# A change to a kernel

A Trainium2 kernel in Tile for eight cores. Each change is traced through the code before it is run; then its result is given, and at the end why.

## The reference

~~~python
import jax, jax.numpy as jnp
from jax import lax
import numpy as np
D_MODEL = 2048
BATCH = 1
SEQ = 256
DEPTH = 1
CHUNK = 64
Q_BLOCK = 128
MIX_WIDTH = D_MODEL
EPS = 1e-6
MLA_HEADS = 8
MLA_Q_LORA = 512
MLA_KV_LORA = 256
MLA_NOPE = 128
MLA_ROPE = 64
MLA_V = 128
ROPE_BASE = 10000.0
SB_HEADS = 8
SB_DIM = 64
FOX_HEADS = 8
FOX_DIM = 64
IN_SIZES = (MLA_Q_LORA, MLA_KV_LORA, MLA_ROPE, 3 * SB_HEADS * SB_DIM, 3 * FOX_HEADS * FOX_DIM, FOX_HEADS)
IN_WIDTH = MLA_Q_LORA + MLA_KV_LORA + MLA_ROPE + 3 * SB_HEADS * SB_DIM + 3 * FOX_HEADS * FOX_DIM + FOX_HEADS
OUT_SIZES = (MLA_HEADS * MLA_V, SB_HEADS * SB_DIM, FOX_HEADS * FOX_DIM)
D_FF = 4 * D_MODEL
kernel_name = 'hybrid_mla_stickbreak_fox_block'
def rms_norm(x, g):
    xf = x.astype(jnp.float32)
    y = xf * lax.rsqrt(jnp.mean(xf * xf, axis=-1, keepdims=True) + EPS)
    return (y * g.astype(jnp.float32)).astype(x.dtype)
def split_sizes(p, sizes):
    idx, acc = [], 0
    for s in sizes[:-1]:
        acc += s
        idx.append(acc)
    return jnp.split(p, idx, axis=-1)
def rope_tables(seq_len, dim):
    pos = jnp.arange(seq_len, dtype=jnp.float32)
    inv = ROPE_BASE ** (-jnp.arange(0, dim, 2, dtype=jnp.float32) / dim)
    ang = pos[:, None] * inv[None, :]
    return jnp.cos(ang), jnp.sin(ang)
def apply_rope(x, cos, sin):
    x1, x2 = jnp.split(x.astype(jnp.float32), 2, axis=-1)
    return jnp.concatenate([x1 * cos - x2 * sin, x2 * cos + x1 * sin], axis=-1).astype(x.dtype)
def head_rms_norm(o, g):
    B, S, H, d = o.shape
    return rms_norm(o, g.reshape(H, d)).reshape(B, S, H * d)
def mla_attention(q_nope, q_rope, k_nope, k_rope, v):
    S = q_nope.shape[1]
    scale = (MLA_NOPE + MLA_ROPE) ** -0.5
    outs = []
    for i in range(S // Q_BLOCK):
        q0, q1 = i * Q_BLOCK, (i + 1) * Q_BLOCK
        s = (jnp.einsum('bqhd,bkhd->bhqk', q_nope[:, q0:q1], k_nope[:, :q1])
             + jnp.einsum('bqhd,bkd->bhqk', q_rope[:, q0:q1], k_rope[:, :q1])).astype(jnp.float32) * scale
        t_pos = jnp.arange(q0, q1)[:, None]
        s_pos = jnp.arange(q1)[None, :]
        allowed = s_pos < (t_pos // CHUNK + 1) * CHUNK
        p = jax.nn.softmax(jnp.where(allowed, s, -jnp.inf), axis=-1)
        outs.append(jnp.einsum('bhqk,bkhd->bqhd', p.astype(v.dtype), v[:, :q1]))
    return jnp.concatenate(outs, axis=1)
def stick_breaking_attention(q, k, v):
    S, d = q.shape[1], q.shape[3]
    scale = d ** -0.5
    outs = []
    for i in range(S // Q_BLOCK):
        q0, q1 = i * Q_BLOCK, (i + 1) * Q_BLOCK
        z = jnp.einsum('bqhd,bkhd->bhqk', q[:, q0:q1], k[:, :q1]).astype(jnp.float32) * scale
        t_pos = jnp.arange(q0, q1)[:, None]
        s_pos = jnp.arange(q1)[None, :]
        strict = s_pos < t_pos
        log_keep = jnp.where(strict, jax.nn.log_sigmoid(-z), 0.0)
        log_stick = lax.cumsum(log_keep, axis=3, reverse=True) - log_keep
        a = jnp.where(strict, jnp.exp(jax.nn.log_sigmoid(z) + log_stick), 0.0)
        outs.append(jnp.einsum('bhqk,bkhd->bqhd', a.astype(v.dtype), v[:, :q1]))
    return jnp.concatenate(outs, axis=1)
def forgetting_attention(q, k, v, log_f):
    S, d = q.shape[1], q.shape[3]
    scale = d ** -0.5
    F = jnp.swapaxes(jnp.cumsum(log_f, axis=1), 1, 2)
    outs = []
    for i in range(S // Q_BLOCK):
        q0, q1 = i * Q_BLOCK, (i + 1) * Q_BLOCK
        s = jnp.einsum('bqhd,bkhd->bhqk', q[:, q0:q1], k[:, :q1]).astype(jnp.float32) * scale
        s = s + F[:, :, q0:q1, None] - F[:, :, None, :q1]
        t_pos = jnp.arange(q0, q1)[:, None]
        s_pos = jnp.arange(q1)[None, :]
        p = jax.nn.softmax(jnp.where(s_pos <= t_pos, s, -jnp.inf), axis=-1)
        outs.append(jnp.einsum('bhqk,bkhd->bqhd', p.astype(v.dtype), v[:, :q1]))
    return jnp.concatenate(outs, axis=1)
def setup_float32(seed: int = 0) -> dict:
    key = jax.random.key(0)
    ks = jax.random.split(key, 20)
    n = jax.random.normal
    f32 = jnp.float32
    L, D = DEPTH, D_MODEL
    return {
        'x': n(ks[0], (BATCH, SEQ, D), f32),
        'c': n(ks[1], (BATCH, D), f32),
        'w_ada': n(ks[2], (L, D, 6 * D), f32) * (0.5 * D ** -0.5),
        'b_ada': n(ks[3], (L, 6 * D), f32) * 0.01,
        'norm_mix': 1.0 + 0.02 * n(ks[4], (L, D), f32),
        'w_in': n(ks[5], (L, D, IN_WIDTH), f32) * D ** -0.5,
        'q_norm': 1.0 + 0.02 * n(ks[6], (L, MLA_Q_LORA), f32),
        'w_uq': n(ks[7], (L, MLA_Q_LORA, MLA_HEADS * (MLA_NOPE + MLA_ROPE)), f32) * MLA_Q_LORA ** -0.5,
        'kv_norm': 1.0 + 0.02 * n(ks[8], (L, MLA_KV_LORA), f32),
        'w_ukv': n(ks[9], (L, MLA_KV_LORA, MLA_HEADS * (MLA_NOPE + MLA_V)), f32) * MLA_KV_LORA ** -0.5,
        'b_forget': 0.1 * n(ks[10], (L, FOX_HEADS), f32),
        'out_norm': 1.0 + 0.02 * n(ks[11], (L, MIX_WIDTH), f32),
        'w_out': n(ks[12], (L, MIX_WIDTH, D), f32) * MIX_WIDTH ** -0.5,
        'norm_ffn': 1.0 + 0.02 * n(ks[13], (L, D), f32),
        'w_ff1': n(ks[14], (L, D, D_FF), f32) * D ** -0.5,
        'w_ff2': n(ks[15], (L, D_FF, D), f32) * D_FF ** -0.5,
        'final_norm': 1.0 + 0.02 * n(ks[16], (D,), f32),
    }
def reference_float32(x, c, w_ada, b_ada, norm_mix, w_in, q_norm, w_uq, kv_norm, w_ukv, b_forget,
              out_norm, w_out, norm_ffn, w_ff1, w_ff2, final_norm):
    B, S, _ = x.shape
    cos, sin = rope_tables(S, MLA_ROPE)
    c_act = jax.nn.silu(c)
    for l in range(DEPTH):
        mod = c_act @ w_ada[l] + b_ada[l]
        sh_a, sc_a, g_a, sh_m, sc_m, g_m = [m[:, None, :] for m in jnp.split(mod, 6, axis=-1)]
        h = rms_norm(x, norm_mix[l]) * (1.0 + sc_a) + sh_a
        p = h @ w_in[l]
        p_cq, p_ckv, p_kr, p_sb, p_fox, p_f = split_sizes(p, IN_SIZES)
        q = (rms_norm(p_cq, q_norm[l]) @ w_uq[l]).reshape(B, S, MLA_HEADS, MLA_NOPE + MLA_ROPE)
        kv = (rms_norm(p_ckv, kv_norm[l]) @ w_ukv[l]).reshape(B, S, MLA_HEADS, MLA_NOPE + MLA_V)
        q_nope = q[..., :MLA_NOPE]
        q_rope = apply_rope(q[..., MLA_NOPE:], cos[None, :, None, :], sin[None, :, None, :])
        k_nope, v_mla = kv[..., :MLA_NOPE], kv[..., MLA_NOPE:]
        k_rope = apply_rope(p_kr, cos[None], sin[None])
        o_mla = mla_attention(q_nope, q_rope, k_nope, k_rope, v_mla)
        q_sb, k_sb, v_sb = [t.reshape(B, S, SB_HEADS, SB_DIM) for t in jnp.split(p_sb, 3, axis=-1)]
        o_sb = stick_breaking_attention(q_sb, k_sb, v_sb)
        q_fx, k_fx, v_fx = [t.reshape(B, S, FOX_HEADS, FOX_DIM) for t in jnp.split(p_fox, 3, axis=-1)]
        log_f = jax.nn.log_sigmoid((p_f + b_forget[l]).astype(jnp.float32))
        o_fx = forgetting_attention(q_fx, k_fx, v_fx, log_f)
        g_mla, g_sb, g_fx = split_sizes(out_norm[l], OUT_SIZES)
        o = jnp.concatenate([head_rms_norm(o_mla, g_mla), head_rms_norm(o_sb, g_sb),
                             head_rms_norm(o_fx, g_fx)], axis=-1)
        x = x + g_a * (o @ w_out[l])
        h = rms_norm(x, norm_ffn[l]) * (1.0 + sc_m) + sh_m
        x = x + g_m * (jnp.square(jax.nn.relu(h @ w_ff1[l])) @ w_ff2[l])
    return rms_norm(x, final_norm)
_drawn_inputs = setup_float32
def setup_float32(seed=0):
    import zlib
    import numpy as np
    out = dict(_drawn_inputs(seed))
    spreads = {}
    factors = {'b_ada': 2.997,
     'norm_mix': 8.0,
     'q_norm': 8.0,
     'kv_norm': 8.0,
     'b_forget': 8.0,
     'out_norm': 21.845,
     'norm_ffn': 16.76,
     'final_norm': 24.563}
    for name, (base, spread) in spreads.items():
        noise = np.random.default_rng([zlib.crc32(name.encode()), seed]).standard_normal(out[name].shape)
        drawn = base * np.exp(spread * noise) if base else spread * noise
        out[name] = __import__('jax').numpy.asarray(drawn.astype(out[name].dtype))
    for name, factor in factors.items():
        out[name] = (out[name] * factor).astype(out[name].dtype)
    return out
def setup_inputs():
    return {k: jnp.asarray(v).astype(jnp.bfloat16) for k, v in setup_float32(0).items()}
def reference(**inputs):
    out = reference_float32(**{k: v.astype(jnp.float32) for k, v in inputs.items()})
    return jax.tree.map(lambda v: v.astype(jnp.bfloat16), out)
~~~

## The kernel

This version passes the check below. Parts that the changes do not touch are left out, as marked.

~~~python
from contextlib import ExitStack
import numpy as np
import concourse.bass as bass
import concourse.tile as tile
from concourse import mybir
CORES = ("core_a", "core_b", "hbm")
BF = mybir.dt.bfloat16
F16 = mybir.dt.float16
F32 = mybir.dt.float32
ACT = mybir.ActivationFunctionType
OP = mybir.AluOpType
AX = mybir.AxisListType
ET = mybir.EngineType
EPS = 1e-6
NEG = -1e30
def input_shard_spec():
    return {
        "w_uq": (None, None, CORES),
        "w_ukv": (None, None, CORES),
        "w_out": (None, None, CORES),
        "norm_mix": (None, CORES),
        "norm_ffn": (None, CORES),
        "w_ff1": (None, None, CORES),
        "w_ff2": (None, CORES, None),
        "final_norm": (CORES,),
        "b_forget": (None, CORES),
    }
def rope_table():
    pos = np.arange(256, dtype=np.float32)
    inv = np.float32(10000.0) ** (-np.arange(0, 64, 2, dtype=np.float32) / np.float32(64))
    ang = pos[:, None] * inv[None, :].astype(np.float32)
    c, s = np.cos(ang).T, np.sin(ang).T
    return np.concatenate([np.tile(c, (2, 1)), np.tile(s, (2, 1))], axis=1).astype(np.float16)
def gate_rows():
    m = np.zeros((8, 128), np.float16)
    m[np.arange(8), 120 + np.arange(8)] = 1.0
    return m
def kernel(tc: tile.TileContext, ins: dict, outs: list) -> None:
    nc = tc.nc
    out = outs[0]
    V, S, G, T = nc.vector, nc.scalar, nc.gpsimd, nc.tensor
    table = nc.inline_tensor(rope_table())
    gates = nc.inline_tensor(gate_rows())
    def mm(o, lhsT, rhs, start, stop):
        return T.matmul(o, lhsT, rhs, start=start, stop=stop, skip_group_check=True)
    with ExitStack() as late:
# ... lines 47 to 49 left out
        def sb(shape, dt, name):
            return sp.tile(shape, dt, name=name, tag=name)
        early = tc.sbuf_pool(name="early", bufs=1)
        ep = early.__enter__()
        def eb(shape, dt, name, tag=None, bufs=1):
            return ep.tile(shape, dt, name=name, tag=tag or name, bufs=bufs)
        def acc(name, shape=(128, 512), dt=F32):
            return pp.tile(list(shape), dt, name=name, tag="acc")
        def tmp(name, shape=(128, 512), dt=F32):
            return pp.tile(list(shape), dt, name=name, tag="tmp")
        S.preload_act_table_set("natural_log_exp_and_others")
        cb = sb([128, 16], BF, "cb")
        S.dma_start(out=cb[:], in_=ins["c"][0].rearrange("(p k) -> p k", k=16))
        wukv = sb([128, 2, 256], BF, "wukv")
        S.dma_start(out=wukv[:], in_=ins["w_ukv"][0].rearrange("(k p) n -> p k n", p=128))
# ... lines 65 to 69 left out
        def after(d, i):
            tc.add_manual_dep(d.ins, i.ins.name,
                              mybir.DependencyInfo(mybir.DependencyClass.Sync, mybir.DependencyReason.DATA),
                              reason="keeps the DMA queues free for an exchange")
        def ld(o, i, depth=4, hold=None):
            d = nc.sync.dma_start(out=o, in_=i)
            if len(chain) >= depth:
                after(d, chain[-depth])
            if hold is not None:
                after(d, hold)
            chain.append(d)
            return d
        xo = sb([128, 2, 256], BF, "xo")
        nc.sync.dma_start(out=xo[:], in_=ins["x"][0].rearrange("(t p) n -> p t n", p=128)[:, :, bass.ds(pid * 256, 256)])
        wada = ins["w_ada"][0].rearrange("(p k) n -> p k n", k=16)
        def ada_tile(blk):
            return eb([128, 16, 256], BF, f"wa{blk}", tag="wa", bufs=4)
        def ada_load(blk, k0=0, k1=16, step=4, **kw):
            for k in range(k0, k1, step):
                ld(wa[blk][:, k:k + step, :], wada[:, k:k + step, bass.ds(pid * 256 + blk * 2048, 256)], **kw)
        wa = {b: ada_tile(b) for b in (1, 0)}
# ... lines 91 to 94 left out
        S.dma_start(out=vr[0:2, :], in_=ins["norm_mix"][0].rearrange("(k p) -> k p", p=128))
        for k0, k1 in ((0, 8), (8, 13), (13, 16)):
            for b in (1, 0):
                ada_load(b, k0, k1, k1 - k0, depth=99)
        win = ins["w_in"][0].rearrange("(r j p) n -> p j r n", p=128, j=2)
        wm = eb([128, 2, 8, 128], BF, "wm")
        for j in range(2):
            ld(wm[:, j, :, :], win[:, j, :, bass.ds(pid * 128 + ((pid + 1) >> 3) * 2888, 128)], depth=99)
        w3 = eb([128, 2, 8, 384], BF, "w3")
        wuq = sb([128, 4, 192], BF, "wuq")
        gsel = sb([128, 1], F16, "gsel")
        vr2 = sb([4, 128], BF, "vr2")
        gr = sb([8, 128], BF, "gr")
        V.memset(gr[:], 1.0)
        bfg = sb([128, 1], BF, "bfg")
        cs = sb([64, 512], F16, "cs")
        wo = sb([128, 16, 256], BF, "wo")
        w1 = sb([128, 8, 2, 1024], BF, "w1")
        w1src = ins["w_ff1"][0].rearrange("(r j p) n -> p r j n", p=128, j=2)
        w2a = sb([128, 8, 1024], BF, "w2a")
        w2src = ins["w_ff2"][0].rearrange("(k p) n -> p k n", p=128)
        def w2_load(dst, n):
            for k in (0, 2, 4, 6):
                ld(dst[:, k:k + 2, (n % 2) * 512:(n % 2) * 512 + 512], w2src[:, k:k + 2, n * 512:(n + 1) * 512])
        def w3_load(j, hold):
            for r0 in (0, 4):
                ld(w3[:, j, r0:r0 + 4, :], win[:, j, r0:r0 + 4, bass.ds(pid * 384 + 832, 384)], hold=hold)
                hold = None
        def loads_attention(hold):
            ld(wuq[:], ins["w_uq"][0].rearrange("(k p) n -> p k n", p=128), hold=hold)
            nc.sync.dma_start(out=cs[:], in_=table[:, :])
            wa[2] = ada_tile(2)
            ada_load(2, 0, 8)
        def wo_load(b, hold=None):
            if b:
                ld(wo[b * 64 - 64:b * 64, 8:16, :],
                   ins["w_out"][0, 512 + b * 512:1024 + b * 512, :].rearrange("(r p) n -> p r n", p=64), hold=hold)
                return
            for r0 in (0, 4):
                ld(wo[:, r0:r0 + 4, :], ins["w_out"][0, r0 * 128:r0 * 128 + 512, :].rearrange("(r p) n -> p r n", p=128))
        def loads_rest(hold):
            ada_load(2, 8, 12, hold=hold)
            ada_load(2, 12, 16)
            wo_load(0)
            wa[4] = ada_tile(4)
            ada_load(4)
            wo_load(1)
            wa[3] = ada_tile(3)
        def w1_load(j, rs, hold=None):
            for r in rs:
                ld(w1[:, r, j, :], w1src[:, r, j, :], hold=hold)
                hold = None
        def loads_ffn(hold):
            w1_load(0, range(2, 8), hold)
            w1_load(1, range(8))
            w2_load(w2a, 0)
            w2_load(w2a, 1)
        def select(t, pat, base, mul, op, f):
            G.affine_select(out=t, in_=t, pattern=pat, compare_op=op, fill=f, base=base, channel_multiplier=mul)
        def const(shape, dt, name, fill, sel=()):
            t = sb(shape, dt, name)
            G.memset(t[:], fill)
            for a in sel:
                select(t[:], *a)
            return t
        a2s = sb([128, 8, 256], F16, "a2s")
        V.memset(a2s[:], 0.0)
        eps = sb([128, 1], F32, "eps")
# ... lines 163 to 167 left out
        ident = const([128, 128], BF, "ident", 1.0, [([[-1, 128]], 0, 1, OP.is_equal, 0.0)])
# ... lines 169 to 172 left out
        pg = sb([128, 8, 256], F16, "pg")
        ssp_all = sb([8, 256], F32, "ssp_all")
# ... lines 175 to 184 left out
        with tc.collective(replica_groups=[list(range(8))], sems=17, shared_outs=[t[:] for t in shared]) as cc:
            sems = list(cc.sems)
            def send(dst, src, repeat=None, rearrange=None):
                sem = sems.pop(0)
                inc = cc.remote_dma_broadcast_einops(dst, src, remote_sem=sem, repeat=repeat, rearrange=rearrange)
                cc.wait_inc(sem, inc, acquire=[dst])
            GATHER = "R p f -> S p R f"
            SCATTER = "R p S f -> S p R f"
# ... lines 193 to 200 left out
            mcaus = const([128, 128], BF, "mcaus", 0.0, [([[-1, 128]], 0, 1, OP.is_ge, NEG)])
            mchunk = const([128, 128], BF, "mchunk", 0.0)
            G.memset(mchunk[0:64, 64:128], NEG)
            mstrict = const([128, 128], BF, "mstrict", 0.0, [([[1, 128]], 0, -1, OP.is_gt, NEG)])
            nrev = const([128, 128], BF, "nrev", -1.0, [([[-1, 128]], 0, 1, OP.is_ge, 0.0)])
            ptri = sb([128, 256], F16, "ptri")
            G.memset(ptri[:], 1.0)
            select(ptri[:, 0:128], [[1, 128]], 0, -1, OP.is_ge, 0.0)
            rot = const([64, 64], BF, "rot", 0.0, [([[-1, 64]], 32, 1, OP.not_equal, 1.0),
                                                  ([[-1, 64]], -32, 1, OP.not_equal, -1.0)])
            fold = const([128, 64], BF, "fold", 0.0)
            for base in (0, 64):
                select(fold[:], [[-1, 64]], -base, 1, OP.not_equal, 1.0)
            blk = const([128, 128], BF, "blk", 0.0)
            G.memset(blk[0:64, 0:64], 1.0)
            G.memset(blk[64:128, 64:128], 1.0)
            ones8 = const([8, 128], F32, "ones8", 1.0)
            fones = const([128, 128], BF, "fones", 1.0)
            G.memset(fones[:, 0:64], 0.0)
            epsb = const([128, 1], F32, "epsb", EPS)
            G.memset(epsb[64:128, :], 0.0)
            tsel = sb([8, 130], F32, "tsel")
            G.memset(tsel[:], 0.0)
            G.memset(tsel[0:4, 0:1], 0.5)
            G.memset(tsel[0:6, 1:130], 1.0)
            G.memset(tsel[0:4, 1:130], 0.0)
            vb = const([128, 4, 128], BF, "vb", 0.0)
            ce = sb([128, 16], F32, "ce")
            S.activation(ce[:], cb[:], ACT.Exp, scale=-1.0)
            V.tensor_scalar_add(ce[:], ce[:], 1.0)
            V.reciprocal(ce[:], ce[:])
            ca = sb([128, 16], F16, "ca")
            V.tensor_mul(ca[:], ce[:], cb[:])
            mps = acc("mps")
            def mod_steps(k0, k1):
                for k in range(k0, k1):
                    for j in range(4):
                        mm(mps[:, j:j + 1], wa[1 - j // 2][:, k, (j % 2) * 128:(j % 2) * 128 + 128], ca[:, k:k + 1],
                           k == 0 and j == 0, k == 15)
# ... lines 240 to 266 left out
            def bcol(b):
                return vc[:, 2 + b:14:6]
# ... lines 269 to 278 left out
            for j in range(2):
                ho = sb([128, 256], F16, f"ho{j}")
                last = V.tensor_scalar(ho[:], xsT[:, j, :], modc[:, j:j + 1], modc[:, 2 + j:3 + j], op0=OP.mult, op1=OP.add)
                send(h_all[j][:], ho[:], repeat=GATHER)
            w3_load(0, last)
            w3_load(1, None)
            warm = tmp("warm")
            for i in range(15):
                mm(warm[:, 0:256], ident16[:], a2s[:, 0, :], i == 0, i == 14)
            vtg = tmp("vtg", (128, 1024), BF)
            T.transpose(vtg[:, 0:8], gr[:], ident[0:8, 0:8])
            gc = sb([128, 8], F32, "gc")
            V.tensor_copy(gc[:], vtg[:, 0:8])
# ... lines 292 to 301 left out
            KS = [(j, r) for j in range(2) for r in range(8)]
# ... lines 303 to 313 left out
            def p3_step(k, i):
                j, r = KS[k]
                if i < 2:
                    mm(p3[i][:, 0:256], w3[:, j, r, i * 128:(i + 1) * 128], h_all[j][:, r, :], k == 0, k == 15)
                    return
                for t in range(2):
                    mm(p3[2 + t][:, 0:128], w3[:, j, r, 256:384], h_all[j][:, r, t * 128:(t + 1) * 128], k == 0, k == 15)
            for k in range(12):
                if k == 2:
                    sst = tmp("sst")
                    mm(sst[0:1, 0:256], ones[:, 0:1], sqp[:], True, True)
                    sso = sb([1, 256], F32, "sso")
                    S.copy(sso[:], sst[0:1, 0:256])
                    send(ssp_all[:], sso[:], repeat="R p f -> S (R p) f")
                for i in range(3):
                    p3_step(k, i)
            for i in range(3):
                for k in range(12, 16):
                    p3_step(k, i)
            wuqr = sb([128, 4, 64], BF, "wuqr")
            G.tensor_scalar(wuqr[:, :, 0:32], wuq[:, :, 160:192], -1.0, None, op0=OP.mult)
            G.tensor_copy(wuqr[:, :, 32:64], wuq[:, :, 128:160])
            def put(eng, pid_e, i, half):
                rows = slice(64 * half, 64 * half + 64)
                dst = a2s[rows, bass.ds((pid_e * 6 + 2 * i + half) & 7, 1), :]
                return (V.tensor_copy if eng is V else S.copy)(dst, p3[i][rows, 0:256].unsqueeze(1))
            v0, v1 = put(V, pid_v, 0, 0), put(V, pid_v, 0, 1)
            s0, s1 = put(S, pid_s, 1, 0), put(S, pid_s, 1, 1)
            def put2(eng, pid_e, t, half):
                rows = slice(64 * half, 64 * half + 64)
                dst = a2s[rows, bass.ds((pid_e * 6 + 4 + half) & 7, 1), t * 128:(t + 1) * 128]
                return (V.tensor_copy if eng is V else S.copy)(dst, p3[2 + t][rows, 0:128].unsqueeze(1))
            v2, v3_ = put2(V, pid_v, 0, 0), put2(V, pid_v, 0, 1)
            s2, s3_ = put2(S, pid_s, 1, 0), put2(S, pid_s, 1, 1)
            by = ((v0, 0, 0), (v1, 1, 0), (s0, 0, 1), (s1, 1, 1), (v2, 0, 2), (v3_, 1, 2), (s2, 0, 3), (s3_, 1, 3))
            for n, (a, h, x) in enumerate(by):
                for b, g, y in by[:n]:
                    if h == g and (a.ins.engine != b.ins.engine):
                        tc.declare_no_dep(a.ins, b.ins, reason="six different slots")
            last = s2
            send(a2r[:], a2s[:], rearrange=SCATTER)
            loads_rest(last)
            st = tmp("st")
            gt = acc("gt")
            r1 = tmp("r1", (64, 512))
            r2 = tmp("r2", (64, 512))
            kps = acc("kps")
            qps = acc("qps")
            vps = acc("vps")
            for t in range(2):
                mm(gt[:, t:t + 1], pg[:, 7, t * 128:(t + 1) * 128], gsel[:], t == 0, True)
            for k in range(4):
                mm(r1[:, 0:256], wuq[:, k, 128:192], pg[:, k, :], k == 0, k == 3)
            mm(st[:, 256:512], tsel[:, 2:130], ssp_all[:], True, True)
            for k in range(4):
                mm(r2[:, 0:256], wuqr[:, k, :], pg[:, k, :], k == 0, k == 3)
            mm(r2[:, 256:512], rot[:], pg[0:64, 6, :], False, True)
            for k in range(2):
                mm(kps[:, 0:256], wukv[:, k, 0:128], pg[:, 4 + k, :], k == 0, k == 1)
            for k in range(4):
                mm(qps[:, 0:256], wuq[:, k, 0:128], pg[:, k, :], k == 0, k == 3)
            fx = sb([128, 2], F32, "fx")
            V.tensor_scalar(fx[:], gt[:, 0:2], -64.0, nbf[:], op0=OP.mult, op1=OP.add)
            fa = sb([128, 2], F32, "fa")
            S.activation(fa[:], fx[:], ACT.Abs)
            S.activation(fa[:], fa[:], ACT.Exp, scale=-1.0)
            S.activation(fa[:], fa[:], ACT.Ln, bias=one1[:])
            rkb = sb([128, 256], F32, "rkb")
            S.activation(rkb[:], st[:, 256:512], ACT.Ln, scale=4096.0 / 256, bias=eps[:])
            S.activation(rkb[:], rkb[:], ACT.Exp, scale=-0.5)
            ra = sb([64, 2, 256], F16, "ra")
            rb = sb([64, 2, 256], F16, "rb")
            rr = sb([64, 2, 256], F16, "rr")
            V.tensor_mul(ra[:, 0, :], r1[:, 0:256], cs[:, 0:256])
            V.tensor_mul(ra[:, 1, :], pg[0:64, 6, :], cs[:, 0:256])
            lf = sb([128, 2], F32, "lf")
            V.scalar_tensor_tensor(out=lf[:], in0=fx[:], scalar=0.0, in1=fa[:], op0=OP.max, op1=OP.add)
            lfh = sb([128, 2, 2], F16, "lfh")
            V.tensor_copy(lfh[:, 0, :], lf[:])
            V.tensor_sub(lfh[:, 1, :], lf[:], lfh[:, 0, :])
            V.tensor_mul(rb[:], r2[:].rearrange("p (a n) -> p a n", a=2), cs[:, 256:512].unsqueeze(1).to_broadcast([64, 2, 256]))
            qnT = sb([128, 256], F16, "qnT")
            S.copy(qnT[:], qps[:, 0:256])
            def got(t, p):
                e = ((p + 2) >> 3, (p >> 2) + 1, (((p + 6) >> 3) & 1) + 2)[t % 3]
                return a2r[:, bass.ds(e + 4 * (t // 3), 1), :].squeeze(1)
            q3 = [sb([128, 256], F16, f"q3{i}") for i in range(2)]
            k3 = [sb([128, 256], F16, f"k3{i}") for i in range(2)]
            v3 = [sb([128, 256], F16, f"v3{i}") for i in range(2)]
            V.tensor_add(rr[:], ra[:], rb[:])
            knT = sb([128, 256], F16, "knT")
            V.tensor_mul(knT[:], kps[:, 0:256], rkb[:])
            V.tensor_scalar(k3[0][:], got(1, pid_v), 32.0, None, op0=OP.mult)
            V.tensor_scalar(q3[0][:], got(0, pid_v), 16.0, None, op0=OP.mult)
            V.tensor_scalar(k3[1][:], got(4, pid_v), 32.0, None, op0=OP.mult)
            V.tensor_scalar(q3[1][:], got(3, pid_v), 16.0, None, op0=OP.mult)
            for i in range(2):
                G.tensor_copy(v3[i][:], got(3 * i + 2, pid_g))
            TILES = ((0, 128), (128, 256))
            fs = tmp("fs")
            for t, (lo, n) in enumerate(TILES):
                mm(fs[:, lo + n - 128:lo + n], ident[:], mcaus[:], t == 0, False)
            for i in range(2):
                f0, f1 = (lfh[:, i, t:t + 1].to_broadcast([128, 128]) for t in range(2))
                mm(fs[:, 0:128], f0, ptri[:, 0:128], False, False)
                mm(fs[:, 128:384], f0, ptri[:], False, False)
                mm(fs[:, 256:384], f1, ptri[:, 0:128], False, False)
            for t in range(2):
                mm(st[:, 2 * t:2 * t + 2], ssp_all[:, t * 128:(t + 1) * 128], tsel[:, 0:2], False, True)
            for t in range(2):
                for k in range(2):
                    mm(vps[:, t * 128:(t + 1) * 128], pg[:, 4 + k, t * 128:(t + 1) * 128], wukv[:, k, 128:256], k == 0 and t == 0, k == 1)
            rc = sb([128, 4], F32, "rc")
            S.activation(rc[:], st[:, 0:4], ACT.Ln, scale=4096.0 / 256, bias=eps[:])
            S.activation(rc[:], rc[:], ACT.Exp, scale=-0.5)
            z = tmp("z")
            ms_ = tmp("msc")
            for t, (lo, n) in enumerate(TILES):
                mm(z[:, 256 * t:256 * t + 128], ident[:], mstrict[:], t == 0, False)
                mm(ms_[:, lo + n - 128:lo + n], ident[:], mchunk[:], t == 0, False)
            mm(z[:, 0:256], k3[0][:, 0:128], q3[0][:], False, False)
            mm(z[:, 256:384], k3[0][:, 128:256], q3[0][:, 128:256], False, False)
            for t, (lo, n) in enumerate(TILES):
                qs = slice(t * 128, (t + 1) * 128)
                mm(ms_[:, lo:lo + n], rr[:, 0, qs], rr[:, 1, 0:n], False, False)
                mm(ms_[:, lo:lo + n], qnT[:, qs], knT[:, 0:n], False, True)
            for t, (lo, n) in enumerate(TILES):
                mm(fs[:, lo:lo + n], q3[1][:, t * 128:(t + 1) * 128], k3[1][:, 0:n], False, True)
            vtp2 = tmp("vtp2", (128, 1024), BF)
            T.transpose(vtp2[:, 0:4], vr2[:], ident[0:4, 0:4])
            vtok = acc("vtok", (128, 8, 64))
            for i in range(2):
                for t in range(2):
                    mm(vtok[:, 2 * i + t, :], v3[i][:, t * 128:(t + 1) * 128], fold[:], i + t == 0, True)
            qsc = sb([128, 2], F32, "qsc")
            V.tensor_scalar(qsc[:], rc[:, 0:4:2], float(4096 * 192.0 ** -0.5), None, op0=OP.mult)
            vsc = sb([128, 4], F32, "vsc")
            V.tensor_scalar(vsc[:], rc[:], 64.0, None, op0=OP.mult)
            vm = sb([128, 2, 128], BF, "vm")
            vc2 = sb([128, 4], F32, "vc2")
            def sm_max(sc, scale, name):
                mx = sb([128, 2], F32, name + "mx")
                for t, (lo, n) in enumerate(TILES):
                    V.reduce_max(mx[:, t:t + 1], sc[:, lo:lo + n], axis=AX.X)
                if scale is None:
                    V.tensor_scalar(mx[:], mx[:], -1.0, None, op0=OP.mult)
                else:
                    V.scalar_tensor_tensor(out=mx[:], in0=mx[:], scalar=-1.0, in1=scale[:], op0=OP.mult, op1=OP.mult)
                return mx
            def sm_exp(sc, mx, scale, name):
                pb = sb([128, 384], BF, name + "pb")
                for t, (lo, n) in enumerate(TILES):
                    S.activation(pb[:, lo:lo + n], sc[:, lo:lo + n], ACT.Exp, bias=mx[:, t:t + 1],
                                 scale=1.0 if scale is None else scale[:, t:t + 1])
                return pb
            def sm_t(pb, name):
                pt = tmp(name + "pt", (128, 1024), BF)
                for i in range(3):
                    T.transpose(pt[:, i * 128:(i + 1) * 128], pb[:, i * 128:(i + 1) * 128], ident[:])
                pT = sb([128, 384], BF, name + "pT")
                V.tensor_copy(pT[:], pt[:, 0:384])
                return pT
            last_op = [None]
            def weigh(o, v, w, first, final):
                mm(o[:, 0:256], v(0), w[:, 0:256], first, False)
                mm(o[:, 128:256], v(1), w[:, 256:384], False, final)
            def head_stat(o, l, onesm, name):
                so = sb([128, 256], BF, name + "so")
                S.square(so[:], o[:, 0:256])
                l2 = sb([128, 256], BF, name + "l2")
                rl = sb([128, 256], BF, name + "rl")
                V.tensor_scalar(rl[:], l[:, 0:256], EPS ** 0.5, None, op0=OP.mult)
                V.tensor_mul(l2[:], rl[:], rl[:])
                mm(o[:, 256:512], onesm[:], l2[:], False, False)
                mm(o[:, 256:512], onesm[:], so[:], False, True)
            def head_norm(o, n, gcol, name, **kw):
                rn = sb([128, 256], F32, name + "rn")
                S.activation(rn[:], o[:, 256:512], ACT.Ln, scale=1.0 / n, **kw)
                S.activation(rn[:], rn[:], ACT.Exp, scale=-0.5)
                oT = sb([128, 256], BF, name + "oT")
                last_op[0] = V.scalar_tensor_tensor(out=oT[:], in0=o[:, 0:256], scalar=gcol, in1=rn[:], op0=OP.mult, op1=OP.mult)
                return oT
            ze = sb([128, 384], F32, "ze")
            S.activation(ze[:], z[:, 0:384], ACT.Abs)
            S.activation(ze[:], ze[:], ACT.Exp, scale=-1.0)
            S.activation(ze[:], ze[:], ACT.Ln, bias=one1[:])
            mmx = sm_max(ms_, qsc, "m")
            mpb = sm_exp(ms_, mmx, qsc, "m")
            fmx = sm_max(fs, None, "f")
            fpb = sm_exp(fs, fmx, None, "f")
            for t in range(2):
                V.tensor_scalar(vm[:, t, :], vps[:, t * 128:(t + 1) * 128], vsc[:, 2 * t + 1:2 * t + 2], None, op0=OP.mult)
            spb = sb([128, 384], BF, "spb")
            V.scalar_tensor_tensor(out=spb[:], in0=z[:, 0:384], scalar=0.0, in1=ze[:], op0=OP.max, op1=OP.add)
            mp2 = acc("mp2")
            def mod_cols(lo, w):
                for i in range(2):
                    for k in range(16):
                        mm(mp2[:, lo + i:lo + i + 1], w[:, k, i * 128:i * 128 + 128], ca[:, k:k + 1], lo + i + k == 0, k == 15)
            def busy(n):
                for _ in range(n):
                    mm(mp2[:, 256:512], ident16[:], a2s[:, 0, :], False, True)
            mod_cols(0, wa[2])
            busy(3)
            mm(z[:, 0:384], nrev[:], spb[:], False, False)
            mm(z[:, 128:256], nones[:], spb[:, 256:384], False, True)
            mpT = sm_t(mpb, "m")
            ab = sb([128, 384], BF, "ab")
            S.activation(ab[:], z[:, 0:384], ACT.Exp)
            for i in range(2):
                V.tensor_scalar(vb[:, 2 * i:2 * i + 2, i * 64:i * 64 + 64], vtok[:, 2 * i:2 * i + 2, :], 64.0, None, op0=OP.mult)
            fpT = sm_t(fpb, "f")
            oa = acc("oa")
            ob = acc("ob")
            msums = tmp("msums")
            fsums = acc("fsums")
            weigh(oa, lambda t: vm[:, t, :], mpT, True, True)
            weigh(msums, lambda t: ones[:], mpT, True, True)
            busy(2)
            weigh(ob, lambda t: vb[:, t, :], ab, True, False)
            weigh(fsums, lambda t: fones[:], fpT, True, True)
            weigh(ob, lambda t: vb[:, 2 + t, :], fpT, False, True)
            head_stat(oa, msums, ones, "m")
            busy(2)
            head_stat(ob, fsums, blk, "b")
            V.tensor_copy(vc2[:], vtp2[:, 0:4])
            oaT = head_norm(oa, 128, vc2[:, 0:1], "m")
            send(oa_all[:], oaT[:], repeat=GATHER)
            wo_load(2, hold=last_op[0])
            obT = head_norm(ob, 64, vc2[:, 1:2], "b", bias=epsb[:])
            send(ob_all[:], obT[:], repeat=GATHER)
            mod_cols(2, wa[4])
            busy(14)
            ada_load(3, hold=last_op[0])
            w1_load(0, range(2))
            ga = sb([128, 2], F32, "ga")
            V.tensor_add(ga[:], mp2[:, 0:2], bcol(2))
            am = sb([128, 2], F32, "am")
            V.scalar_tensor_tensor(out=am[:], in0=mp2[:, 2:4], scalar=1.0, in1=bcol(4), op0=OP.add, op1=OP.add)
            V.tensor_mul(am[:], am[:], vc2[:, 2:4])
            gaa = sb([128, 2], F32, "gaa")
            V.tensor_mul(gaa[:], ga[:], am[:])
# ... lines 556 to 579 left out
            early.__exit__(None, None, None)
            lp = late.enter_context(tc.sbuf_pool(name="late", bufs=1, reuse_waits="tile"))
            cur = [16448 + 8192]
            def lb(shape, dt, name, off=None):
                if off is None:
                    off = cur[0]
                    cur[0] += (int(np.prod(shape[1:])) * (4 if dt == F32 else 2) + 63) // 64 * 64
                return lp.tile(shape, dt, name=name, tag=name, offset=off)
# ... lines 588 to 602 left out
            def ff1(j, rs, fs_):
                for r in rs:
                    for f in fs_:
                        mm(up[f][:, 0:257], w1[:, r, j, f * 128:(f + 1) * 128], y_all[j][:, r, :], j + r == 0, (j, r) == (1, 7))
            F = range(8)
# ... lines 608 to 644 left out
            banks = [acc, tmp]
            def ff2_block(h, n, split=False):
                w, c = (w2a, w2b)[n // 2], (n % 2) * 512
                if not split:
# ... lines 649 to 692 left out
            def s3_of(h):
                s3 = sb([128, 1], F32, f"s3{h}")
                V.reduce_sum(s3[:], ss3_all[h][:], axis=AX.XY)
                S.activation(s3[:], s3[:], ACT.Ln, scale=1.0 / 2048, bias=eps[:])
                S.activation(s3[:], s3[:], ACT.Exp, scale=-0.5)
                return s3
# ... lines 699 to 708 left out
~~~

## The check

Each version is built for the chip and then run in the instruction-level simulator with its race detector on. The run must end, and the outputs must be finite and agree with the reference within bounds. A version can fail by a data race, a semaphore race, a deadlock, NaN or inf, wrong values, a read of memory that it has not written, or a refusal by the build. The simulator fills memory that was never written with NaN and refuses most reads of bytes that still belong to an earlier tile. Tile gives a tile its slot at its first write; tiles of one tag take their slots in the order in which the code first writes them, while other ready work may be reordered; a deadlock over slots is found when the kernel is built.

## Change 1, to the kernel above

~~~diff
--- before.py
+++ after.py
@@ -30,7 +30,7 @@
     inv = np.float32(10000.0) ** (-np.arange(0, 64, 2, dtype=np.float32) / np.float32(64))
     ang = pos[:, None] * inv[None, :].astype(np.float32)
     c, s = np.cos(ang).T, np.sin(ang).T
-    return np.concatenate([np.tile(c, (2, 1)), np.tile(s, (2, 1))], axis=1).astype(np.float16)
+    return np.concatenate([c, c, s, s], axis=0).astype(np.float16)
 def gate_rows():
     m = np.zeros((8, 128), np.float16)
     m[np.arange(8), 120 + np.arange(8)] = 1.0
@@ -101,13 +101,13 @@
         for j in range(2):
             ld(wm[:, j, :, :], win[:, j, :, bass.ds(pid * 128 + ((pid + 1) >> 3) * 2888, 128)], depth=99)
         w3 = eb([128, 2, 8, 384], BF, "w3")
-        wuq = sb([128, 4, 192], BF, "wuq")
+        wuq = sb([128, 4, 256], BF, "wuq")
         gsel = sb([128, 1], F16, "gsel")
         vr2 = sb([4, 128], BF, "vr2")
         gr = sb([8, 128], BF, "gr")
         V.memset(gr[:], 1.0)
         bfg = sb([128, 1], BF, "bfg")
-        cs = sb([64, 512], F16, "cs")
+        cs = sb([128, 256], F16, "cs")
         wo = sb([128, 16, 256], BF, "wo")
         w1 = sb([128, 8, 2, 1024], BF, "w1")
         w1src = ins["w_ff1"][0].rearrange("(r j p) n -> p r j n", p=128, j=2)
@@ -121,7 +121,7 @@
                 ld(w3[:, j, r0:r0 + 4, :], win[:, j, r0:r0 + 4, bass.ds(pid * 384 + 832, 384)], hold=hold)
                 hold = None
         def loads_attention(hold):
-            ld(wuq[:], ins["w_uq"][0].rearrange("(k p) n -> p k n", p=128), hold=hold)
+            ld(wuq[:, :, 0:192], ins["w_uq"][0].rearrange("(k p) n -> p k n", p=128), hold=hold)
             nc.sync.dma_start(out=cs[:], in_=table[:, :])
             wa[2] = ada_tile(2)
             ada_load(2, 0, 8)
@@ -139,7 +139,9 @@
             wa[4] = ada_tile(4)
             ada_load(4)
             wo_load(1)
+            wo_load(2)
             wa[3] = ada_tile(3)
+            ada_load(3)
         def w1_load(j, rs, hold=None):
             for r in rs:
                 ld(w1[:, r, j, :], w1src[:, r, j, :], hold=hold)
@@ -206,25 +208,6 @@
             ptri = sb([128, 256], F16, "ptri")
             G.memset(ptri[:], 1.0)
             select(ptri[:, 0:128], [[1, 128]], 0, -1, OP.is_ge, 0.0)
-            rot = const([64, 64], BF, "rot", 0.0, [([[-1, 64]], 32, 1, OP.not_equal, 1.0),
-                                                  ([[-1, 64]], -32, 1, OP.not_equal, -1.0)])
-            fold = const([128, 64], BF, "fold", 0.0)
-            for base in (0, 64):
-                select(fold[:], [[-1, 64]], -base, 1, OP.not_equal, 1.0)
-            blk = const([128, 128], BF, "blk", 0.0)
-            G.memset(blk[0:64, 0:64], 1.0)
-            G.memset(blk[64:128, 64:128], 1.0)
-            ones8 = const([8, 128], F32, "ones8", 1.0)
-            fones = const([128, 128], BF, "fones", 1.0)
-            G.memset(fones[:, 0:64], 0.0)
-            epsb = const([128, 1], F32, "epsb", EPS)
-            G.memset(epsb[64:128, :], 0.0)
-            tsel = sb([8, 130], F32, "tsel")
-            G.memset(tsel[:], 0.0)
-            G.memset(tsel[0:4, 0:1], 0.5)
-            G.memset(tsel[0:6, 1:130], 1.0)
-            G.memset(tsel[0:4, 1:130], 0.0)
-            vb = const([128, 4, 128], BF, "vb", 0.0)
             ce = sb([128, 16], F32, "ce")
             S.activation(ce[:], cb[:], ACT.Exp, scale=-1.0)
             V.tensor_scalar_add(ce[:], ce[:], 1.0)
@@ -280,6 +263,29 @@
                 ho = sb([128, 256], F16, f"ho{j}")
                 last = V.tensor_scalar(ho[:], xsT[:, j, :], modc[:, j:j + 1], modc[:, 2 + j:3 + j], op0=OP.mult, op1=OP.add)
                 send(h_all[j][:], ho[:], repeat=GATHER)
+            rot = const([64, 128], BF, "rot", 0.0, [([[-1, 128]], 0, 1, OP.not_equal, 1.0),
+                                                   ([[-1, 128]], 96, 1, OP.not_equal, 1.0)])
+            select(rot[:, 64:128], [[-1, 64]], -32, 1, OP.not_equal, -1.0)
+            twice = const([128, 128], BF, "twice", 0.0)
+            for base in (0, 64, -64):
+                select(twice[:], [[-1, 128]], base, 1, OP.not_equal, 1.0)
+            fold = const([128, 64], BF, "fold", 0.0)
+            for base in (0, 64):
+                select(fold[:], [[-1, 64]], -base, 1, OP.not_equal, 1.0)
+            blk = const([128, 128], BF, "blk", 0.0)
+            G.memset(blk[0:64, 0:64], 1.0)
+            G.memset(blk[64:128, 64:128], 1.0)
+            ones8 = const([8, 128], F32, "ones8", 1.0)
+            fones = const([128, 128], BF, "fones", 1.0)
+            G.memset(fones[:, 0:64], 0.0)
+            epsb = const([128, 1], F32, "epsb", EPS)
+            G.memset(epsb[64:128, :], 0.0)
+            tsel = sb([8, 130], F32, "tsel")
+            G.memset(tsel[:], 0.0)
+            G.memset(tsel[0:4, 0:1], 0.5)
+            G.memset(tsel[0:6, 1:130], 1.0)
+            G.memset(tsel[0:4, 1:130], 0.0)
+            vb = const([128, 4, 128], BF, "vb", 0.0)
             w3_load(0, last)
             w3_load(1, None)
             warm = tmp("warm")
@@ -318,8 +324,12 @@
                     return
                 for t in range(2):
                     mm(p3[2 + t][:, 0:128], w3[:, j, r, 256:384], h_all[j][:, r, t * 128:(t + 1) * 128], k == 0, k == 15)
+            vc2 = sb([128, 4], F32, "vc2")
             for k in range(12):
                 if k == 2:
+                    vtp2 = tmp("vtp2", (128, 1024), BF)
+                    T.transpose(vtp2[:, 0:4], vr2[:], ident[0:4, 0:4])
+                    V.tensor_copy(vc2[:], vtp2[:, 0:4])
                     sst = tmp("sst")
                     mm(sst[0:1, 0:256], ones[:, 0:1], sqp[:], True, True)
                     sso = sb([1, 256], F32, "sso")
@@ -330,9 +340,8 @@
             for i in range(3):
                 for k in range(12, 16):
                     p3_step(k, i)
-            wuqr = sb([128, 4, 64], BF, "wuqr")
-            G.tensor_scalar(wuqr[:, :, 0:32], wuq[:, :, 160:192], -1.0, None, op0=OP.mult)
-            G.tensor_copy(wuqr[:, :, 32:64], wuq[:, :, 128:160])
+            G.tensor_scalar(wuq[:, :, 192:224], wuq[:, :, 160:192], -1.0, None, op0=OP.mult)
+            G.tensor_copy(wuq[:, :, 224:256], wuq[:, :, 128:160])
             def put(eng, pid_e, i, half):
                 rows = slice(64 * half, 64 * half + 64)
                 dst = a2s[rows, bass.ds((pid_e * 6 + 2 * i + half) & 7, 1), :]
@@ -353,45 +362,51 @@
             last = s2
             send(a2r[:], a2s[:], rearrange=SCATTER)
             loads_rest(last)
+            TILES = ((0, 128), (128, 256))
             st = tmp("st")
             gt = acc("gt")
-            r1 = tmp("r1", (64, 512))
-            r2 = tmp("r2", (64, 512))
+            rp = tmp("rp")
             kps = acc("kps")
             qps = acc("qps")
             vps = acc("vps")
             for t in range(2):
                 mm(gt[:, t:t + 1], pg[:, 7, t * 128:(t + 1) * 128], gsel[:], t == 0, True)
+            mm(rp[:, 256:512], rot[:], pg[0:64, 6, :], True, True)
             for k in range(4):
-                mm(r1[:, 0:256], wuq[:, k, 128:192], pg[:, k, :], k == 0, k == 3)
+                mm(rp[:, 0:256], wuq[:, k, 128:256], pg[:, k, :], False, k == 3)
             mm(st[:, 256:512], tsel[:, 2:130], ssp_all[:], True, True)
-            for k in range(4):
-                mm(r2[:, 0:256], wuqr[:, k, :], pg[:, k, :], k == 0, k == 3)
-            mm(r2[:, 256:512], rot[:], pg[0:64, 6, :], False, True)
+            for t in range(2):
+                mm(st[:, 2 * t:2 * t + 2], ssp_all[:, t * 128:(t + 1) * 128], tsel[:, 0:2], False, True)
             for k in range(2):
                 mm(kps[:, 0:256], wukv[:, k, 0:128], pg[:, 4 + k, :], k == 0, k == 1)
-            for k in range(4):
-                mm(qps[:, 0:256], wuq[:, k, 0:128], pg[:, k, :], k == 0, k == 3)
             fx = sb([128, 2], F32, "fx")
             V.tensor_scalar(fx[:], gt[:, 0:2], -64.0, nbf[:], op0=OP.mult, op1=OP.add)
             fa = sb([128, 2], F32, "fa")
             S.activation(fa[:], fx[:], ACT.Abs)
             S.activation(fa[:], fa[:], ACT.Exp, scale=-1.0)
             S.activation(fa[:], fa[:], ACT.Ln, bias=one1[:])
+            rq = sb([128, 256], F16, "rq")
+            rk = sb([128, 256], F16, "rk")
+            V.tensor_mul(rk[:], rp[:, 256:512], cs[:])
+            mm(kps[:, 256:512], twice[:], rk[:], False, True)
+            for k in range(4):
+                mm(qps[:, 0:256], wuq[:, k, 0:128], pg[:, k, :], k == 0, k == 3)
+            V.tensor_mul(rq[:], rp[:, 0:256], cs[:])
             rkb = sb([128, 256], F32, "rkb")
             S.activation(rkb[:], st[:, 256:512], ACT.Ln, scale=4096.0 / 256, bias=eps[:])
             S.activation(rkb[:], rkb[:], ACT.Exp, scale=-0.5)
-            ra = sb([64, 2, 256], F16, "ra")
-            rb = sb([64, 2, 256], F16, "rb")
-            rr = sb([64, 2, 256], F16, "rr")
-            V.tensor_mul(ra[:, 0, :], r1[:, 0:256], cs[:, 0:256])
-            V.tensor_mul(ra[:, 1, :], pg[0:64, 6, :], cs[:, 0:256])
+            rc = sb([128, 4], F32, "rc")
+            S.activation(rc[:], st[:, 0:4], ACT.Ln, scale=4096.0 / 256, bias=eps[:])
+            S.activation(rc[:], rc[:], ACT.Exp, scale=-0.5)
             lf = sb([128, 2], F32, "lf")
             V.scalar_tensor_tensor(out=lf[:], in0=fx[:], scalar=0.0, in1=fa[:], op0=OP.max, op1=OP.add)
             lfh = sb([128, 2, 2], F16, "lfh")
             V.tensor_copy(lfh[:, 0, :], lf[:])
             V.tensor_sub(lfh[:, 1, :], lf[:], lfh[:, 0, :])
-            V.tensor_mul(rb[:], r2[:].rearrange("p (a n) -> p a n", a=2), cs[:, 256:512].unsqueeze(1).to_broadcast([64, 2, 256]))
+            knT = sb([128, 256], F16, "knT")
+            V.tensor_mul(knT[:], kps[:, 0:256], rkb[:])
+            rkk = sb([128, 256], F16, "rkk")
+            V.tensor_copy(rkk[:], kps[:, 256:512])
             qnT = sb([128, 256], F16, "qnT")
             S.copy(qnT[:], qps[:, 0:256])
             def got(t, p):
@@ -400,47 +415,35 @@
             q3 = [sb([128, 256], F16, f"q3{i}") for i in range(2)]
             k3 = [sb([128, 256], F16, f"k3{i}") for i in range(2)]
             v3 = [sb([128, 256], F16, f"v3{i}") for i in range(2)]
-            V.tensor_add(rr[:], ra[:], rb[:])
-            knT = sb([128, 256], F16, "knT")
-            V.tensor_mul(knT[:], kps[:, 0:256], rkb[:])
             V.tensor_scalar(k3[0][:], got(1, pid_v), 32.0, None, op0=OP.mult)
             V.tensor_scalar(q3[0][:], got(0, pid_v), 16.0, None, op0=OP.mult)
             V.tensor_scalar(k3[1][:], got(4, pid_v), 32.0, None, op0=OP.mult)
             V.tensor_scalar(q3[1][:], got(3, pid_v), 16.0, None, op0=OP.mult)
             for i in range(2):
                 G.tensor_copy(v3[i][:], got(3 * i + 2, pid_g))
-            TILES = ((0, 128), (128, 256))
+            z = tmp("z")
             fs = tmp("fs")
             for t, (lo, n) in enumerate(TILES):
+                mm(z[:, 256 * t:256 * t + 128], ident[:], mstrict[:], t == 0, False)
                 mm(fs[:, lo + n - 128:lo + n], ident[:], mcaus[:], t == 0, False)
             for i in range(2):
                 f0, f1 = (lfh[:, i, t:t + 1].to_broadcast([128, 128]) for t in range(2))
                 mm(fs[:, 0:128], f0, ptri[:, 0:128], False, False)
                 mm(fs[:, 128:384], f0, ptri[:], False, False)
                 mm(fs[:, 256:384], f1, ptri[:, 0:128], False, False)
-            for t in range(2):
-                mm(st[:, 2 * t:2 * t + 2], ssp_all[:, t * 128:(t + 1) * 128], tsel[:, 0:2], False, True)
+            mm(z[:, 0:256], k3[0][:, 0:128], q3[0][:], False, False)
+            mm(z[:, 256:384], k3[0][:, 128:256], q3[0][:, 128:256], False, False)
+            ms_ = tmp("msc")
+            for t, (lo, n) in enumerate(TILES):
+                qs = slice(t * 128, (t + 1) * 128)
+                mm(ms_[:, lo + n - 128:lo + n], ident[:], mchunk[:], t == 0, False)
+                mm(ms_[:, lo:lo + n], rq[:, qs], rkk[:, 0:n], False, False)
+                mm(ms_[:, lo:lo + n], qnT[:, qs], knT[:, 0:n], False, True)
+            for t, (lo, n) in enumerate(TILES):
+                mm(fs[:, lo:lo + n], q3[1][:, t * 128:(t + 1) * 128], k3[1][:, 0:n], False, True)
             for t in range(2):
                 for k in range(2):
                     mm(vps[:, t * 128:(t + 1) * 128], pg[:, 4 + k, t * 128:(t + 1) * 128], wukv[:, k, 128:256], k == 0 and t == 0, k == 1)
-            rc = sb([128, 4], F32, "rc")
-            S.activation(rc[:], st[:, 0:4], ACT.Ln, scale=4096.0 / 256, bias=eps[:])
-            S.activation(rc[:], rc[:], ACT.Exp, scale=-0.5)
-            z = tmp("z")
-            ms_ = tmp("msc")
-            for t, (lo, n) in enumerate(TILES):
-                mm(z[:, 256 * t:256 * t + 128], ident[:], mstrict[:], t == 0, False)
-                mm(ms_[:, lo + n - 128:lo + n], ident[:], mchunk[:], t == 0, False)
-            mm(z[:, 0:256], k3[0][:, 0:128], q3[0][:], False, False)
-            mm(z[:, 256:384], k3[0][:, 128:256], q3[0][:, 128:256], False, False)
-            for t, (lo, n) in enumerate(TILES):
-                qs = slice(t * 128, (t + 1) * 128)
-                mm(ms_[:, lo:lo + n], rr[:, 0, qs], rr[:, 1, 0:n], False, False)
-                mm(ms_[:, lo:lo + n], qnT[:, qs], knT[:, 0:n], False, True)
-            for t, (lo, n) in enumerate(TILES):
-                mm(fs[:, lo:lo + n], q3[1][:, t * 128:(t + 1) * 128], k3[1][:, 0:n], False, True)
-            vtp2 = tmp("vtp2", (128, 1024), BF)
-            T.transpose(vtp2[:, 0:4], vr2[:], ident[0:4, 0:4])
             vtok = acc("vtok", (128, 8, 64))
             for i in range(2):
                 for t in range(2):
@@ -450,7 +453,6 @@
             vsc = sb([128, 4], F32, "vsc")
             V.tensor_scalar(vsc[:], rc[:], 64.0, None, op0=OP.mult)
             vm = sb([128, 2, 128], BF, "vm")
-            vc2 = sb([128, 4], F32, "vc2")
             def sm_max(sc, scale, name):
                 mx = sb([128, 2], F32, name + "mx")
                 for t, (lo, n) in enumerate(TILES):
@@ -499,12 +501,11 @@
             S.activation(ze[:], ze[:], ACT.Ln, bias=one1[:])
             mmx = sm_max(ms_, qsc, "m")
             mpb = sm_exp(ms_, mmx, qsc, "m")
+            spb = sb([128, 384], BF, "spb")
+            V.scalar_tensor_tensor(out=spb[:], in0=z[:, 0:384], scalar=0.0, in1=ze[:], op0=OP.max, op1=OP.add)
             fmx = sm_max(fs, None, "f")
-            fpb = sm_exp(fs, fmx, None, "f")
             for t in range(2):
                 V.tensor_scalar(vm[:, t, :], vps[:, t * 128:(t + 1) * 128], vsc[:, 2 * t + 1:2 * t + 2], None, op0=OP.mult)
-            spb = sb([128, 384], BF, "spb")
-            V.scalar_tensor_tensor(out=spb[:], in0=z[:, 0:384], scalar=0.0, in1=ze[:], op0=OP.max, op1=OP.add)
             mp2 = acc("mp2")
             def mod_cols(lo, w):
                 for i in range(2):
@@ -513,13 +514,14 @@
             def busy(n):
                 for _ in range(n):
                     mm(mp2[:, 256:512], ident16[:], a2s[:, 0, :], False, True)
-            mod_cols(0, wa[2])
-            busy(3)
+            busy(8)
             mm(z[:, 0:384], nrev[:], spb[:], False, False)
             mm(z[:, 128:256], nones[:], spb[:, 256:384], False, True)
             mpT = sm_t(mpb, "m")
             ab = sb([128, 384], BF, "ab")
             S.activation(ab[:], z[:, 0:384], ACT.Exp)
+            fpb = sm_exp(fs, fmx, None, "f")
+            busy(2)
             for i in range(2):
                 V.tensor_scalar(vb[:, 2 * i:2 * i + 2, i * 64:i * 64 + 64], vtok[:, 2 * i:2 * i + 2, :], 64.0, None, op0=OP.mult)
             fpT = sm_t(fpb, "f")
@@ -536,16 +538,14 @@
             head_stat(oa, msums, ones, "m")
             busy(2)
             head_stat(ob, fsums, blk, "b")
-            V.tensor_copy(vc2[:], vtp2[:, 0:4])
             oaT = head_norm(oa, 128, vc2[:, 0:1], "m")
             send(oa_all[:], oaT[:], repeat=GATHER)
-            wo_load(2, hold=last_op[0])
             obT = head_norm(ob, 64, vc2[:, 1:2], "b", bias=epsb[:])
             send(ob_all[:], obT[:], repeat=GATHER)
+            mod_cols(0, wa[2])
             mod_cols(2, wa[4])
             busy(14)
-            ada_load(3, hold=last_op[0])
-            w1_load(0, range(2))
+            w1_load(0, range(2), hold=last_op[0])
             ga = sb([128, 2], F32, "ga")
             V.tensor_add(ga[:], mp2[:, 0:2], bcol(2))
             am = sb([128, 2], F32, "am")
~~~

### Trace

1. The diff in order:
- `rope_table` stacks to [128,256] instead of [64,512], and `cs` follows.
- `wuq` widens to 256 columns, with only 0:192 loaded.
- `wo_load(2)` and `ada_load(3)` move into `loads_rest`.
- The constants move below the `h_all` sends. `rot` becomes [64,128], and `twice` is new.
- `vtp2`/`vc2` (tag tmp) move to k == 2 of the `p3` loop.
- `wuqr` becomes columns 192:256 of `wuq`.
- `r1`/`r2` become one bank `rp`. `kps[:, 256:512]` gains the `twice` product. `rq`, `rk`, `rkk` replace `ra`, `rb`, `rr`. The `st`/`rc` work moves up.
- `z`, `fs`, `msc` are reordered, and so are `spb` and `fpb`.
- `mod_cols(0, wa[2])` moves behind the `ob_all` send, and `busy(8)` becomes the first writer of `mp2`.
- `w1_load(0, range(2))` gains a hold.

2. Table and query rotation. `c` and `s` are [32,256], so the concat gives rows 0:64 cos and 64:128 sin. The Pool writes `wuq` 192:224 = -x2 weights and 224:256 = x1 weights. `wuq[:, k, 128:256]` therefore gives rows x1, x2, -x2, x1, and after `cs`: x1c, x2c, -x2s, x1s. Every column is written, by the DMA or by the Pool, before the matmul reads it in program order.

3. `rot`. The fill lands where the affine value is 0. Base 0 gives column p, so rows 0:64 copy the key. Base 96 gives column p+96: p=0 goes to 96 and p=31 to 127, which are the x1 rows. The third select, on the slice 64:128, gives p-32: p=32 goes to column 64 and p=63 to 95, value -1, which are the -x2 rows. This matches the layout of `cs`.

4. `twice` is 1 at columns p, p+64 and p-64, so output m sums `rk` rows m mod 64 and its partner. Rows 0:64 and 64:128 of `kps[:, 256:512]` both hold the finished rotated key. The dot with `rq` over 128 rows is (xc + rotated s)·k, equal to the old 64-row product. The scales are unchanged, since neither version multiplies the key rope by `rkb`.

5. Is `rp` accumulation right with the halves started in the other order? The `rot` matmul has start=True on 256:512 and clears the bank's bits. Columns 0:256 at k=0 find clear bits and overwrite; k=1..3 add. For `kps`, k=0 clears, then `twice` on 256:512 overwrites. `st` starts on 256:512, then columns 0:4 overwrite. The Trainium skill's PSUM page states this per-column rule, and TensorE matmuls land in program order. The vector products take one PSUM input each, which is legal.

6. Scores. `msc` t=0: `mchunk` starts on 0:128, then rope and nope add. t=1: `mchunk` overwrites 256:384; the product on 128:384 overwrites its first half and adds on the rest. `z` and `fs` keep their starts. `rkk`, `rq` and `knT` are written before use.

7. Tag tmp. First writes run vtp2, sst, rp, st, z, fs, msc, mpt, fpt, msums. The pool size is left out; eight banks and two tags suggest four each. `msc` needs one of the first four slots: `rp` ends at `rq`, `st` at `rc`, both ahead of it. `mpt` takes the other. `fpt` follows the release of `msc` at `mpb`. `vtp2` is copied out at once, where before it was held until after `head_stat`. No cycle is seen. The load of `vr2` is left out, but every omitted span between its allocation and its old use also precedes the new use.

8. Tag wa, four slots: wa1, wa0, wa2, wa4, then wa3. The fifth needs wa1 or wa0, whose reader `mod_steps` ends before the `h_all` sends. Loading wa3 in `loads_rest` does not depend on wa2, so delaying `mod_cols(0, wa[2])` does not block it. `wo_load(2)` writes rows 64:128 of columns 8:16, separate from `wo_load(1)`. The holds concern traffic only.

9. Moved constants. `tsel`, `fold`, `blk`, `fones`, `epsb` and `vb` are first read in printed lines after their new place. `ones8` has no printed reader; the omitted lines are not judged. Space: `ra`, `rb`, `rr` and `wuqr` leave 3584 bytes per partition, more than `rq`, `rk`, `rkk`, `twice` and the wider `rot` and `wuq` add.

10. `mp2`. `busy(8)` writes `mp2[:, 256:512]` with start=False before any start in this tile. What does it add to? The acc order is gt, kps, qps, vps, vtok, mp2. If `mp2` inherits from `qps`, columns 256:512 have clear bits and `busy` overwrites. If it inherits from `kps`, the `twice` matmul left those bits set, so `busy` adds onto finite leftovers of `kps`. Whether that add counts as a refused read is not settled by the printed code.

11. Do those sums reach a result? Printed reads take only `mp2[:, 0:2]` and `2:4`. `mod_cols(0)` has lo+i+k == 0 at its first matmul, so start=True clears the bank. Column 0 then accumulates k=1..15; column 1 at k=0 overwrites. `mod_cols(2)` finds clear bits at columns 2 and 3. All gate values begin clean, and the junk stays in 256:512. Numerically this closes.

12. `fpb` after `ab` on ScalarE: `ab` needs `z`, which needs `spb`, and `spb` now comes earlier on VectorE. `fmx` is read after it is written. The send order and the semaphore pops are unchanged, so no wait gains another increment.

13. Weighing: the rotation algebra, the bank starts and the slot order all close. The riskiest new access is `busy(8)` on the unstarted `mp2`. Its values are kept out of results by their columns, 256:512, which no printed read of `mp2` takes; a stale-byte refusal (G) on that accumulate is the remaining possibility. A pass is the more likely forecast.

Verdict before the run: it passes the check (chance of passing: 66 in 100).

### Result

The version passed the check.

## Why change 1 passed

A near version gave wrong values:

~~~text
AssertionError: relative error 6.989920e-01 > 2e-2
assert 0.6989919781764476 < 0.02
~~~

From that version to this one:

~~~diff
--- before.py
+++ after.py
@@ -209,27 +209,4 @@
             G.memset(ptri[:], 1.0)
             select(ptri[:, 0:128], [[1, 128]], 0, -1, OP.is_ge, 0.0)
-            rot = const([64, 128], BF, "rot", 0.0, [([[-1, 128]], 0, 1, OP.not_equal, 1.0),
-                                                   ([[-1, 128]], 96, 1, OP.not_equal, 1.0),
-                                                   ([[-1, 128]], 32, 1, OP.not_equal, -1.0)])
-            twice = const([128, 128], BF, "twice", 0.0)
-            for base in (0, 64, -64):
-                select(twice[:], [[-1, 128]], base, 1, OP.not_equal, 1.0)
-            fold = const([128, 64], BF, "fold", 0.0)
-            for base in (0, 64):
-                select(fold[:], [[-1, 64]], -base, 1, OP.not_equal, 1.0)
-            blk = const([128, 128], BF, "blk", 0.0)
-            G.memset(blk[0:64, 0:64], 1.0)
-            G.memset(blk[64:128, 64:128], 1.0)
-            ones8 = const([8, 128], F32, "ones8", 1.0)
-            fones = const([128, 128], BF, "fones", 1.0)
-            G.memset(fones[:, 0:64], 0.0)
-            epsb = const([128, 1], F32, "epsb", EPS)
-            G.memset(epsb[64:128, :], 0.0)
-            tsel = sb([8, 130], F32, "tsel")
-            G.memset(tsel[:], 0.0)
-            G.memset(tsel[0:4, 0:1], 0.5)
-            G.memset(tsel[0:6, 1:130], 1.0)
-            G.memset(tsel[0:4, 1:130], 0.0)
-            vb = const([128, 4, 128], BF, "vb", 0.0)
             ce = sb([128, 16], F32, "ce")
             S.activation(ce[:], cb[:], ACT.Exp, scale=-1.0)
@@ -287,4 +264,27 @@
                 last = V.tensor_scalar(ho[:], xsT[:, j, :], modc[:, j:j + 1], modc[:, 2 + j:3 + j], op0=OP.mult, op1=OP.add)
                 send(h_all[j][:], ho[:], repeat=GATHER)
+            rot = const([64, 128], BF, "rot", 0.0, [([[-1, 128]], 0, 1, OP.not_equal, 1.0),
+                                                   ([[-1, 128]], 96, 1, OP.not_equal, 1.0)])
+            select(rot[:, 64:128], [[-1, 64]], -32, 1, OP.not_equal, -1.0)
+            twice = const([128, 128], BF, "twice", 0.0)
+            for base in (0, 64, -64):
+                select(twice[:], [[-1, 128]], base, 1, OP.not_equal, 1.0)
+            fold = const([128, 64], BF, "fold", 0.0)
+            for base in (0, 64):
+                select(fold[:], [[-1, 64]], -base, 1, OP.not_equal, 1.0)
+            blk = const([128, 128], BF, "blk", 0.0)
+            G.memset(blk[0:64, 0:64], 1.0)
+            G.memset(blk[64:128, 64:128], 1.0)
+            ones8 = const([8, 128], F32, "ones8", 1.0)
+            fones = const([128, 128], BF, "fones", 1.0)
+            G.memset(fones[:, 0:64], 0.0)
+            epsb = const([128, 1], F32, "epsb", EPS)
+            G.memset(epsb[64:128, :], 0.0)
+            tsel = sb([8, 130], F32, "tsel")
+            G.memset(tsel[:], 0.0)
+            G.memset(tsel[0:4, 0:1], 0.5)
+            G.memset(tsel[0:6, 1:130], 1.0)
+            G.memset(tsel[0:4, 1:130], 0.0)
+            vb = const([128, 4, 128], BF, "vb", 0.0)
             w3_load(0, last)
             w3_load(1, None)
~~~

The place that could most easily have broken is the sign pattern of the rotated key. `rp[:, 256:512]` is `rot` transposed times `pg[0:64, 6, :]`, and its rows must match `cs`: x1, x2, -x2, x1.

A fill lands where base + p - column is 0. Base 0 gives column p; base 96 gives column p + 96, inside 128 only for p = 0 to 31. The -1 fill needs p = 32 to 63 at columns 64 to 95 only. `select(rot[:, 64:128], [[-1, 64]], -32, 1, OP.not_equal, -1.0)` does that: the slice column is p - 32, so p below 32 falls outside.

The near version used `([[-1, 128]], 32, 1, OP.not_equal, -1.0)` over all 128 columns. That gives column p + 32, so p = 32 to 63 reach 64 to 95 as wanted, but p = 0 to 31 also write -1 at columns 32 to 63. Rows 32 to 63 of the product become x2 - x1, and the rotated key is wrong for every token. The values stay finite, which fits the relative error 6.989920e-01 against 2e-2. The constants' new place alone likely changes no value.

`twice` then sums rows m and its partner, and `rq` carries the same layout.

On a chip. No chip run of this version is shown, and a pass in the simulator leaves that open.

The trace in hindsight. The forecast was right, and step 3 decided it: it works the third fill out on the slice as p - 32, with p = 32 at column 64 and p = 63 at 95. It did not state that p below 32 falls outside the slice, which is the exact danger, but the columns it gave are correct. Steps 2 and 4 carry the layout through `cs` and `twice`.

Recounted: step 9's 3584 bytes is 1024 three times plus 512; the additions are 512 for each of `rq`, `rk`, `rkk`, 256 for `twice`, 128 for `rot`, 512 for `wuq`, so 2432. `cs` also shrinks by 512. 

Step 7 guessed the pool size, and step 10 left open whether `busy(8)` could be refused; the pass settles that for the simulator only.

To carry over. When an `affine_select` fill paints a diagonal into a wider tile, list the column reached by the first and last partition of every fill, and check that the view's bounds cut off the partitions that must not be painted.
